# A change to a kernel

A Trainium2 kernel in Tile. Each change is traced through the code before it is run; then its result is given, and at the end why.

## The inputs

From the reference program:

~~~python
D_MODEL = 1024
BATCH = 1
SEQ = 512
DEPTH = 1
ROPE_THETA = 500000.0
EPS = 1e-6
Q_BLOCK = 128
D_FF = 2816
MLA_HEADS = 8
MLA_Q_RANK = 256
MLA_KV_RANK = 128
MLA_NOPE = 64
MLA_ROPE = 32
MLA_V = 64
MLA_WIDTH = MLA_HEADS * MLA_V
DIFF_HEADS = 4
DIFF_HEAD_DIM = 64
DIFF_ROT = DIFF_HEAD_DIM // 4
DIFF_WIDTH = DIFF_HEADS * 2 * DIFF_HEAD_DIM
IN_SPLITS = (MLA_Q_RANK, MLA_KV_RANK, MLA_ROPE, DIFF_WIDTH, DIFF_WIDTH, DIFF_WIDTH, D_MODEL, D_MODEL)
IN_COLS = sum(IN_SPLITS)
kernel_name = "hybrid_mla_diffattn_gated_macaron"
_first_inputs = setup_inputs
_narrow_inputs = setup_inputs
~~~

The reference program's inputs, by name, type and shape:

~~~text
x: float32 [1, 512, 1024]
positions: int32 [1, 512]
ffn1_norm: float32 [1, 1024]
ffn1_w_gate: float32 [1, 1024, 2816]
ffn1_w_up: float32 [1, 1024, 2816]
ffn1_w_down: float32 [1, 2816, 1024]
mix_norm: float32 [1, 1024]
w_in: float32 [1, 1024, 4000]
mla_q_norm: float32 [1, 256]
mla_w_uq: float32 [1, 256, 768]
mla_kv_norm: float32 [1, 128]
mla_w_ukv: float32 [1, 128, 1024]
diff_lam_q1: float32 [1, 64]
diff_lam_k1: float32 [1, 64]
diff_lam_q2: float32 [1, 64]
diff_lam_k2: float32 [1, 64]
diff_subln: float32 [1, 128]
w_proj_mla: float32 [1, 512, 1024]
w_proj_diff: float32 [1, 512, 1024]
w_out: float32 [1, 1024, 1024]
ffn2_norm: float32 [1, 1024]
ffn2_w_gate: float32 [1, 1024, 2816]
ffn2_w_up: float32 [1, 1024, 2816]
ffn2_w_down: float32 [1, 2816, 1024]
final_norm: float32 [1024]
~~~

## The kernel

This version passes the check below.

~~~python
import math
from contextlib import ExitStack
import concourse.bass as bass
import concourse.tile as tile
from concourse import mybir
from concourse._compat import with_exitstack
F32 = mybir.dt.float32
F32R = mybir.dt.float32r
I32 = mybir.dt.int32
AF = mybir.ActivationFunctionType
ALU = mybir.AluOpType
AX = mybir.AxisListType
P = 128
T = 512
NB = T // P
DM = 1024
KT = DM // P
FF = 2816
FT = FF // P
EPS = 1e-6
NH = 8
NOPE = 64
ROPE = 32
VD = 64
DH = 4
HD = 64
ROT = 16
MLA_SCALE = (NOPE + ROPE) ** -0.5
DIFF_SCALE = HD ** -0.5
LAM_INIT = 0.8 - 0.6 * math.exp(-0.3 * 0)
TWO_PI = 2.0 * math.pi
C1 = 6.28125
C2 = TWO_PI - C1
PI_LO = 3.1415925
MAGIC = 12582912.0
RSQRT_MAGIC = float(0x5F3759DF)
BIG = 1e30
BF16 = mybir.dt.bfloat16
EN = mybir.EngineType
WARM = 10
CUT = 448
MLA_LAG = 2
MLA_FILL = (2, 2, 3, 3)
DIFF_FILL = 3
def as_f32(ap):
    return ap.bitcast(F32)
@with_exitstack
def hybrid_layer_kernel(ctx: ExitStack, tc: tile.TileContext, x, positions,
                        ffn1_norm, ffn1_w_gate, ffn1_w_up, ffn1_w_down, mix_norm, w_in,
                        mla_q_norm, mla_w_uq, mla_kv_norm, mla_w_ukv,
                        diff_lam_q1, diff_lam_k1, diff_lam_q2, diff_lam_k2, diff_subln,
                        w_proj_mla, w_proj_diff, w_out,
                        ffn2_norm, ffn2_w_gate, ffn2_w_up, ffn2_w_down, final_norm,
                        rope_const, out):
    nc = tc.nc
    vec, act, pool, pe = nc.vector, nc.scalar, nc.gpsimd, nc.tensor
    const = ctx.enter_context(tc.tile_pool(name="const", bufs=1))
    small = ctx.enter_context(tc.tile_pool(name="small", bufs=4))
    wraw = ctx.enter_context(tc.tile_pool(name="wraw", bufs=2))
    wspl = ctx.enter_context(tc.tile_pool(name="wspl", bufs=3))
    psum = ctx.enter_context(tc.tile_pool(name="psum", bufs=2, space=bass.MemoryType.PSUM))
    BANKS = dict(gb=2, sc=3, tp=2, pv=1)
    def bank(tag="gb"):
        return psum.tile([P, T], F32, name="bank_" + tag, tag=tag, bufs=BANKS[tag])
    ident = const.tile([P, P], F32, name="ident")
    pool.memset(ident, 1.0)
    pool.affine_select(out=ident, in_=ident, compare_op=ALU.is_equal, fill=0.0, base=0,
                       pattern=[[-1, P]], channel_multiplier=1)
    ones = const.tile([P, 1], F32, name="ones")
    pool.memset(ones, 1.0)
    cmask = const.tile([P, T], F32, name="cmask")
    pool.memset(cmask, 0.0)
    pool.affine_select(out=cmask[:, T - P:T], in_=cmask[:, T - P:T], compare_op=ALU.is_ge, fill=-BIG,
                       base=0, pattern=[[-1, P]], channel_multiplier=1)
    def load(view, eng=None):
        _, a, b = view.shape
        t = wraw.tile([P, a, b], F32, name="raw", tag="raw")
        (eng or nc.sync).dma_start(out=t, in_=view)
        return t
    def split(src, eng=None):
        shape = list(src.shape)
        hi = wspl.tile(shape, F32R, name="whi", tag="whi")
        lo = wspl.tile(shape, F32R, name="wlo", tag="wlo")
        act.copy(hi, src)
        (eng or vec).tensor_tensor(out=lo, in0=src, in1=as_f32(hi), op=ALU.subtract)
        return hi, lo
    def kview(w, c0, c1):
        return w[0].rearrange("(a p) n -> p a n", p=P)[:, :, c0:c1]
    def mm3(ps, wh, wl, xh, xl, start, stop):
        pe.matmul(ps, wl, xh, start=start, stop=False)
        pe.matmul(ps, wh, xh, start=False, stop=False)
        pe.matmul(ps, wh, xl, start=False, stop=stop)
    def gemm(ps, whl, sel, xs):
        wh, wl = whl
        n = len(xs)
        for k, (xh, xl) in enumerate(xs):
            mm3(ps, sel(wh, k), sel(wl, k), xh, xl, k == 0, k == n - 1)
    def gemm_steps(ps, whl, sel, xs):
        wh, wl = whl
        n = len(xs)
        for k, (xh, xl) in enumerate(xs):
            mm3(ps, sel(wh, k), sel(wl, k), xh, xl, k == 0, k == n - 1)
            if k < n - 1:
                yield
    def kcols(w, k):
        return w[:, k, :]
    gain_groups = (((ffn1_norm, "ffn1", 8),),
                   ((mix_norm, "mix", 8), (ffn2_norm, "ffn2", 8), (mla_q_norm, "q", 2), (mla_kv_norm, "kv", 1),
                    (diff_subln, "sub", 1)))
    gains = {}
    def load_gains(where, group, eng):
        rows = sum(n for _, _, n in group)
        grow = where.tile([rows, P], F32, name="grow", tag=f"grow{rows}")
        r0 = 0
        for ap, name, n in group:
            eng.dma_start(out=grow[r0:r0 + n, :], in_=ap.rearrange("o (a p) -> (o a) p", p=P))
            r0 += n
        return grow
    def turn_gains(group, grow):
        rows = grow.shape[0]
        gc = const.tile([P, rows], F32, name="gc", tag=f"gc{rows}")
        ps = bank("pv")
        pe.transpose(ps[:, 0:rows], grow, ident[0:rows, 0:rows])
        vec.tensor_copy(gc, ps[:, 0:rows])
        r0 = 0
        for _, name, n in group:
            gains[name] = gc[:, r0:r0 + n]
            r0 += n
    def gain(name, k):
        return gains[name][:, k:k + 1]
    def rsqrt_cols(ssq, inv_n, n, name):
        v = small.tile([P, n], F32, name="rs_v")
        vec.tensor_scalar(out=v, in0=ssq, scalar1=inv_n, scalar2=EPS, op0=ALU.mult, op1=ALU.add)
        i = small.tile([P, n], I32, name="rs_i")
        vec.tensor_scalar(out=i, in0=v.bitcast(I32), scalar1=1, scalar2=None, op0=ALU.logical_shift_right)
        y = small.tile([P, n], F32, name=name, tag="rs_y")
        vec.tensor_scalar(out=y.bitcast(I32), in0=i, scalar1=-1.0, scalar2=RSQRT_MAGIC,
                          op0=ALU.mult, op1=ALU.add)
        h = small.tile([P, n], F32, name="rs_h")
        vec.tensor_scalar(out=h, in0=v, scalar1=-0.5, scalar2=None, op0=ALU.mult)
        for _ in range(3):
            t = small.tile([P, n], F32, name="rs_t")
            vec.tensor_tensor(out=t, in0=y, in1=y, op=ALU.mult)
            vec.tensor_tensor(out=t, in0=t, in1=h, op=ALU.mult)
            vec.scalar_tensor_tensor(out=y, in0=t, scalar=1.5, in1=y, op0=ALU.add, op1=ALU.mult)
        return y
    def bcast_cols(r):
        ps = bank("sc")
        for tb in range(NB):
            pe.matmul(ps[:, tb * P:(tb + 1) * P], r[:, tb:tb + 1].broadcast_to([P, P]), ident,
                      start=True, stop=True)
        return ps
    def ssq_cols(sq):
        ps = bank("sc")
        for tb in range(NB):
            pe.matmul(ps[:, tb:tb + 1], sq[:, tb * P:(tb + 1) * P], ones, start=True, stop=True)
        return ps[:, 0:NB]
    Rb = const.tile([P, T], F32, name="Rb")
    dram = ctx.enter_context(tc.tile_pool(name="dram", bufs=1, space=bass.MemoryType.DRAM))
    x1d = dram.tile([KT, P, T], F32, name="x1d")
    xg_stack = ExitStack()
    xgp = xg_stack.enter_context(tc.tile_pool(name="xgp", bufs=KT))
    ffn1_stack = ExitStack()
    xpool = ffn1_stack.enter_context(tc.tile_pool(name="xpool", bufs=1))
    work = ffn1_stack.enter_context(tc.tile_pool(name="work", bufs=2))
    xt = [xpool.tile([P, T], F32, name=f"xt{k}") for k in range(KT)]
    def gain_split(src, gain):
        xh = xgp.tile([P, T], F32R, name="xh", tag="xh")
        xl = xgp.tile([P, T], F32R, name="xl", tag="xl")
        act.activation(xh, src, AF.Copy, scale=gain)
        vec.scalar_tensor_tensor(out=xl, in0=src, scalar=gain, in1=as_f32(xh), op0=ALU.mult, op1=ALU.subtract)
        return xh, xl
    def set_R(r):
        ps = bcast_cols(r)
        vec.tensor_copy(Rb, ps)
    tbl = ExitStack()
    tcs = tbl.enter_context(tc.tile_pool(name="tcs", bufs=1, side="right"))
    tbl_a = ExitStack()
    tqk = tbl_a.enter_context(tc.tile_pool(name="tqk", bufs=1, side="right"))
    with tc.tile_pool(name="xnat", bufs=1) as xnp:
        xn = xnp.tile([P, NB, DM], F32, name="xn")
        xv = x[0].rearrange("(b p) d -> p b d", p=P)
        grow1 = load_gains(xnp, gain_groups[0], act)
        grow2 = load_gains(xnp, gain_groups[1], pool)
        early = []
        for c in range(4):
            cs = slice(c * 256, (c + 1) * 256)
            nc.sync.dma_start(out=xn[:, :, cs], in_=xv[:, :, cs])
            if c == 0:
                early.append(load(kview(ffn1_w_gate, 0, P)))
        early.append(load(kview(ffn1_w_up, 0, P)))
        warm = xnp.tile([P, T], BF16, name="warm")
        vec.memset(warm, 0.0)
        with tc.manual_schedule(engines={EN.PE, EN.Activation, EN.DVE}):
            ps_first = [bank(), bank()]
            first_w = [[xnp.tile([P, KT, P], F32R, name=f"first_{n}{j}") for n in ("hi", "lo")] for j in range(2)]
            xg = []
            tps = {}
            def turn(*ks):
                for k in ks:
                    ps = tps[k] = bank(("sc", "tp", "sc", "tp", "sc", "pv", "sc", "tp")[k])
                    for tb in range(NB):
                        pe.transpose(ps[:, tb * P:(tb + 1) * P], xn[:, tb, k * P:(k + 1) * P], ident)
            def first_gemm(j, *ks):
                wh, wl = first_w[j]
                for k in ks:
                    mm3(ps_first[j], wh[:, k, :], wl[:, k, :], xg[k][0], xg[k][1], k == 0, k == KT - 1)
            def split_x(*ks):
                for k in ks:
                    xg.append(gain_split(tps[k], gain("ffn1", k)))
            def split_w(j, halves=(0, 1)):
                wh, wl = first_w[j]
                for h in halves:
                    ks = slice(4 * h, 4 * h + 4)
                    act.copy(wh[:, ks, :], early[j][:, ks, :])
                    vec.tensor_tensor(out=wl[:, ks, :], in0=early[j][:, ks, :], in1=as_f32(wh[:, ks, :]),
                                      op=ALU.subtract)
            def keep_x(*ks):
                for k in ks:
                    act.copy(xt[k], tps[k])
            for _ in range(WARM):
                pe.matmul(ps_first[1], warm[:, 0:P], warm, start=True, stop=True)
            turn(0, 1)
            turn_gains(gain_groups[0], grow1)
            turn(2, 3)
            split_w(0, (0,))
            split_x(0, 1)
            split_w(0, (1,))
            first_gemm(0, 0, 1)
            split_x(2, 3)
            keep_x(0, 1)
            turn(4, 5)
            first_gemm(0, 2, 3)
            split_x(4, 5)
            keep_x(2, 3)
            split_w(1)
            turn(6, 7)
            first_gemm(0, 4, 5)
            split_x(6, 7)
            first_gemm(1, 0, 1, 2, 3)
            keep_x(4, 5, 6, 7)
            first_gemm(0, 6, 7)
            first_gemm(1, 4, 5, 6, 7)
            ssq = small.tile([P, NB], F32, name="ssq0")
            for tb in range(NB):
                junk = xnp.tile([P, DM], F32, name="junk", tag=f"junk{tb % 2}")
                if tb % 2:
                    act.activation(junk, xn[:, tb, :], AF.Square, accum_out=ssq[:, tb:tb + 1])
                else:
                    vec.tensor_tensor_reduce(out=junk, in0=xn[:, tb, :], in1=xn[:, tb, :], scale=1.0, scalar=0.0,
                                             op0=ALU.mult, op1=ALU.add, accum_out=ssq[:, tb:tb + 1])
            turn_gains(gain_groups[1], grow2)
        r0 = rsqrt_cols(ssq, 1.0 / DM, NB, "r0")
        subg = const.tile([P, 1], F32, name="subg")
        vec.tensor_scalar(out=subg, in0=gain("sub", 0), scalar1=1.0 - LAM_INIT, scalar2=None, op0=ALU.mult)
    def sumsq_add(work, acc, k, src):
        if k == 0:
            vec.tensor_tensor(out=acc, in0=src, in1=src, op=ALU.mult)
        else:
            sq = work.tile([P, T], F32, name="sq", tag="sq")
            act.activation(sq, src, AF.Square)
            vec.tensor_tensor(out=acc, in0=acc, in1=sq, op=ALU.add)
    def ffn_up(work, hp, w_gate, w_up, xg, r, first=None, extra=None):
        hs = []
        def finish(ps_g, ps_u):
            g = work.tile([P, T], F32, name="g", tag="g")
            u = work.tile([P, T], F32, name="u", tag="u")
            vec.tensor_tensor(out=g, in0=ps_g, in1=Rb, op=ALU.mult)
            act.activation(g, g, AF.Silu)
            vec.tensor_tensor(out=u, in0=ps_u, in1=Rb, op=ALU.mult)
            vec.scalar_tensor_tensor(out=g, in0=g, scalar=0.5, in1=u, op0=ALU.mult, op1=ALU.mult)
            hh = hp.tile([P, T], F32R, name="hh", tag="hh")
            hl = hp.tile([P, T], F32R, name="hl", tag="hl")
            act.copy(hh, g)
            vec.tensor_tensor(out=hl, in0=g, in1=as_f32(hh), op=ALU.subtract)
            hs.append((hh, hl))
        f = 0 if first is None else 1
        while f < FT:
            if extra is not None:
                extra(f)
            n = 1 if f % 2 else 2
            raw_g = load(kview(w_gate, f * P, (f + n) * P))
            raw_u = load(kview(w_up, f * P, (f + n) * P))
            for s in range(n):
                ps_g, ps_u = (bank("tp"), bank("sc")) if (f + s) % 2 else (bank(), bank())
                gemm(ps_g, split(raw_g[:, :, s * P:(s + 1) * P]), kcols, xg)
                if r is not None:
                    set_R(r)
                    r = None
                gemm(ps_u, split(raw_u[:, :, s * P:(s + 1) * P]), kcols, xg)
                if first is not None:
                    finish(*first)
                    first = None
                finish(ps_g, ps_u)
            f += n
        return hs
    rc = const.tile([P, 20], F32, name="rc")
    pool.dma_start(out=rc, in_=rope_const)
    tables = [(tqk if j < 3 else tcs).tile([P, T], F32, name=f"table{j}") for j in range(5)]
    t_even, t_odd, t_kr, t_cos, t_sin = tables
    def rope_table(f):
        j = f // 2 - 2
        if f % 2 or not 0 <= j < 5:
            return
        c = rc[:, 4 * j:4 * j + 4]
        t = tables[j]
        pos = work.tile([P, T], I32, name="pos", tag="sq")
        pool.dma_start(out=pos, in_=positions[0].partition_broadcast(P))
        a = work.tile([P, T], F32, name="ang", tag="g")
        kk = work.tile([P, T], F32, name="kk", tag="u")
        vec.tensor_copy(a, pos)
        vec.tensor_scalar(out=a, in0=a, scalar1=c[:, 0:1], scalar2=None, op0=ALU.mult)
        vec.tensor_scalar(out=kk, in0=a, scalar1=c[:, 1:2], scalar2=1.0 / TWO_PI, op0=ALU.add, op1=ALU.mult)
        vec.tensor_scalar(out=kk, in0=kk, scalar1=MAGIC, scalar2=None, op0=ALU.add)
        vec.tensor_scalar(out=kk, in0=kk, scalar1=MAGIC, scalar2=None, op0=ALU.subtract)
        vec.scalar_tensor_tensor(out=a, in0=kk, scalar=-C1, in1=a, op0=ALU.mult, op1=ALU.add)
        vec.scalar_tensor_tensor(out=a, in0=kk, scalar=-C2, in1=a, op0=ALU.mult, op1=ALU.add)
        vec.tensor_scalar(out=a, in0=a, scalar1=c[:, 1:2], scalar2=PI_LO, op0=ALU.add, op1=ALU.min)
        vec.tensor_scalar(out=a, in0=a, scalar1=-PI_LO, scalar2=None, op0=ALU.max)
        act.activation(t, a, AF.Sin)
        vec.tensor_scalar(out=t, in0=t, scalar1=c[:, 2:3], scalar2=c[:, 3:4], op0=ALU.mult, op1=ALU.add)
    with tc.tile_pool(name="h1", bufs=FT) as hp:
        hs = ffn_up(work, hp, ffn1_w_gate, ffn1_w_up, xg, r0, ps_first, rope_table)
        xg = []
        acc = work.tile([P, T], F32, name="acc", tag="u")
        wd = ffn1_w_down[0].rearrange("(a p) n -> p a n", p=P)
        for n2 in range(KT // 2):
            pss = [bank(), bank()]
            for f0, f1 in ((0, 8), (8, 16), (16, 22)):
                raw = load(wd[:, f0:f1, n2 * 256:(n2 + 1) * 256])
                for s in range(2):
                    wh, wl = split(raw[:, :, s * P:(s + 1) * P])
                    for f in range(f0, f1):
                        mm3(pss[s], wh[:, f - f0, :], wl[:, f - f0, :], hs[f][0], hs[f][1], f == 0, f == FT - 1)
            for s in range(2):
                k = n2 * 2 + s
                vec.tensor_tensor(out=xt[k], in0=xt[k], in1=pss[s], op=ALU.add)
                pool.dma_start(out=x1d[k], in_=xt[k])
                xg.append(gain_split(xt[k], gain("mix", k)))
                sumsq_add(work, acc, k, xt[k])
    r1 = rsqrt_cols(ssq_cols(acc), 1.0 / DM, NB, "r1")
    r1c = const.tile([P, NB], F32, name="r1c")
    vec.tensor_copy(r1c, r1)
    ffn1_stack.close()
    off = dict(cq=0, ckv=256, kr=384, dq=416, dk=928, dv=1440, gm=1952, gd=2976)
    mix = ExitStack()
    ymp = mix.enter_context(tc.tile_pool(name="ymp", bufs=NH // 2))
    ep = mix.enter_context(tc.tile_pool(name="ep", bufs=3))
    zp = mix.enter_context(tc.tile_pool(name="zp", bufs=2))
    qad = dram.tile([DH, 4, 64, T], F32, name="qad")
    kad = dram.tile([DH, 4, 64, T], F32, name="kad")
    kld = dram.tile([DH, P, T], F32, name="kld")
    gd_ = {nm: dram.tile([KT, P, T], F32, name=f"{nm}_d") for nm in ("gm", "gd")}
    dvd = dram.tile([P, DH, NB, 2, P], F32, name="dvd")
    mla = ExitStack()
    ml = mla.enter_context(tc.tile_pool(name="ml", bufs=1))
    lat = ExitStack()
    lt = lat.enter_context(tc.tile_pool(name="lt", bufs=1))
    tmp_stack = ExitStack()
    tp = tmp_stack.enter_context(tc.tile_pool(name="tp", bufs=1))
    def lat_norm(pss, gname, inv_n, name):
        hls = []
        sqa = ep.tile([P, T], F32, name="lsq", tag="e")
        for j, ps in enumerate(pss):
            z = ep.tile([P, T], F32, name="z", tag="e")
            vec.tensor_tensor(out=z, in0=ps, in1=Rb, op=ALU.mult)
            zh = lt.tile([P, T], F32R, name=f"{name}h{j}")
            zl = lt.tile([P, T], F32R, name=f"{name}l{j}")
            g = gain(gname, j)
            act.activation(zh, z, AF.Copy, scale=g)
            vec.scalar_tensor_tensor(out=zl, in0=z, scalar=g, in1=as_f32(zh), op0=ALU.mult, op1=ALU.subtract)
            hls.append((zh, zl))
            if j == 0:
                act.activation(sqa, z, AF.Square)
            else:
                act.activation(z, z, AF.Square)
                vec.tensor_tensor(out=sqa, in0=sqa, in1=z, op=ALU.add)
        return hls, rsqrt_cols(ssq_cols(sqa), inv_n, NB, f"r_{name}")
    raw = load(kview(w_in, 0, 256))
    ps_cq = [bank(), bank()]
    gemm(ps_cq[0], split(raw[:, :, 0:P]), kcols, xg)
    gemm(ps_cq[1], split(raw[:, :, P:2 * P]), kcols, xg)
    set_R(r1)
    raw = load(kview(w_in, 256, 416))
    ps_ckv = bank("tp")
    gemm(ps_ckv, split(raw[:, :, 0:P]), kcols, xg)
    cq, rq = lat_norm(ps_cq, "q", 1.0 / 256, "cq")
    wkr = tp.tile([P, KT, P], F32R, name="wkr")
    for d, s0, s1 in ((0, 0, 32), (32, 16, 32), (48, 0, 16)):
        n = s1 - s0
        src = raw[:, :, P + s0:P + s1]
        act.copy(wkr[:, :, d:d + n], src)
        vec.tensor_tensor(out=wkr[:, :, 64 + d:64 + d + n], in0=src, in1=as_f32(wkr[:, :, d:d + n]),
                          op=ALU.subtract)
    ps_k = bank("tp")
    for k in range(KT):
        pe.matmul(ps_k, wkr[:, k, :], xg[k][0], start=(k == 0), stop=False)
        pe.matmul(ps_k, wkr[:, k, :], xg[k][1], start=False, stop=(k == KT - 1))
    rq_ps = bcast_cols(rq)
    ckv, rkv = lat_norm([ps_ckv], "kv", 1.0 / 128, "ckv")
    ch, cl = ckv[0]
    for t in (t_even, t_odd):
        vec.tensor_tensor(out=t, in0=t, in1=rq_ps, op=ALU.mult)
    for t in (t_kr, t_cos, t_sin):
        vec.tensor_tensor(out=t, in0=t, in1=Rb, op=ALU.mult)
    rep = tp.tile([P, P], F32, name="rep")
    vec.tensor_copy(rep[:, 0:32], ident[:, 0:32])
    for j in range(1, 4):
        vec.tensor_tensor(out=rep[:, 0:32], in0=rep[:, 0:32], in1=ident[:, 32 * j:32 * j + 32], op=ALU.add)
    for j in range(1, 4):
        vec.tensor_copy(rep[:, 32 * j:32 * j + 32], rep[:, 0:32])
    krt = tp.tile([P, T], F32, name="krt")
    vec.tensor_tensor(out=krt, in0=ps_k, in1=t_kr, op=ALU.mult)
    ps_kr = bank("sc")
    pe.matmul(ps_kr, rep, krt, start=True, stop=True)
    kt_h = [ml.tile([P, T], F32R, name=f"kth{o}") for o in range(2)]
    kt_l = [ml.tile([P, T], F32R, name=f"ktl{o}") for o in range(2)]
    for o in range(2):
        rows = slice(64, 128) if o == 0 else slice(0, 64)
        act.copy(kt_h[o][rows, :], ps_kr[rows, :])
        vec.tensor_tensor(out=kt_l[o][rows, :], in0=ps_kr[rows, :], in1=as_f32(kt_h[o][rows, :]), op=ALU.subtract)
    pss = [bank(t) for t in ("gb", "gb", "tp", "pv")]
    dvv = w_in[0].rearrange("(a p) n -> p a n", p=P)[:, :, off["dv"]:off["dv"] + 512]
    for k4 in range(2):
        raw = load(dvv[:, 4 * k4:4 * k4 + 4, :])
        for k2 in range(2):
            wh, wl = split(raw[:, 2 * k2:2 * k2 + 2, :])
            for kk in range(2):
                k = 4 * k4 + 2 * k2 + kk
                for tb in range(NB):
                    ts = slice(tb * P, (tb + 1) * P)
                    xh, xl = xg[k][0][:, ts], xg[k][1][:, ts]
                    pe.matmul(pss[tb], xh, wl[:, kk, :], start=(k == 0), stop=False)
                    pe.matmul(pss[tb], xh, wh[:, kk, :], start=False, stop=False)
                    pe.matmul(pss[tb], xl, wh[:, kk, :], start=False, stop=(k == KT - 1))
    rkvb = lt.tile([P, T], F32, name="rkvb")
    vec.tensor_copy(rkvb, bcast_cols(rkv))
    lamv = tp.tile([P, 4, HD], F32, name="lamv")
    for j, ap in enumerate((diff_lam_q1, diff_lam_k1, diff_lam_q2, diff_lam_k2)):
        pool.dma_start(out=lamv[:, j, :], in_=ap[0].partition_broadcast(P))
    nlam = const.tile([P, 1], F32, name="nlam")
    lsum = small.tile([P, 2], F32, name="lsum")
    for j in range(2):
        lj = small.tile([P, HD], F32, name="lj", bufs=1)
        vec.tensor_tensor(out=lj, in0=lamv[:, 2 * j, :], in1=lamv[:, 2 * j + 1, :], op=ALU.mult)
        vec.tensor_reduce(out=lsum[:, j:j + 1], in_=lj, axis=AX.X, op=ALU.add)
    act.activation(lsum, lsum, AF.Exp)
    vec.tensor_tensor(out=nlam, in0=lsum[:, 0:1], in1=lsum[:, 1:2], op=ALU.subtract)
    vec.tensor_scalar(out=nlam, in0=nlam, scalar1=-1.0, scalar2=-LAM_INIT, op0=ALU.mult, op1=ALU.add)
    for tb in range(NB):
        vh = zp.tile([P, T], F32R, name="vh", tag="zh")
        vl = zp.tile([P, T], F32R, name="vl", tag="zl")
        act.activation(vh, pss[tb], AF.Copy, scale=r1c[:, tb:tb + 1])
        vec.scalar_tensor_tensor(out=vl, in0=pss[tb], scalar=r1c[:, tb:tb + 1], in1=as_f32(vh),
                                 op0=ALU.mult, op1=ALU.subtract)
        nc.sync.dma_start(out=dvd[:, :, tb, 0, :], in_=as_f32(vh).rearrange("p (h c) -> p h c", c=P))
        nc.sync.dma_start(out=dvd[:, :, tb, 1, :], in_=as_f32(vl).rearrange("p (h c) -> p h c", c=P))
    tmp_stack.close()
    rawq = wraw.tile([P, 2, NH, NOPE + ROPE], F32, name="rawq", tag="raw")
    nc.sync.dma_start(out=rawq, in_=mla_w_uq[0].rearrange("(a p) (h c) -> p a h c", p=P, c=NOPE + ROPE))
    uqh = [wspl.tile([P, NH, P], F32R, name="whi", tag="whi") for _ in range(2)]
    uql = [wspl.tile([P, NH, P], F32R, name="wlo", tag="wlo") for _ in range(2)]
    even = ((0, 0, 96), (96, 80, 96), (112, 64, 80))
    odd = ((64, 0, 64), (32, 64, 96), (0, 80, 96), (16, 64, 80))
    for a in range(2):
        for o, cs in ((0, even), (1, odd)):
            for d, s0, s1 in cs:
                dh = uqh[a][:, o::2, d:d + s1 - s0]
                src = rawq[:, a, o::2, s0:s1]
                act.copy(dh, src)
                vec.tensor_tensor(out=uql[a][:, o::2, d:d + s1 - s0], in0=src, in1=as_f32(dh), op=ALU.subtract)
    qf = []
    for h in range(NH):
        ps = bank(("gb", "sc")[h % 2])
        for a in range(2):
            mm3(ps, uqh[a][:, h, :], uql[a][:, h, :], cq[a][0], cq[a][1], a == 0, a == 1)
        q = ml.tile([P, T], F32, name=f"qf{h}")
        vec.tensor_tensor(out=q, in0=ps, in1=(t_even, t_odd)[h % 2], op=ALU.mult)
        qf.append(q)
    rawkv = wraw.tile([P, NH, P], F32, name="rawkv", tag="raw")
    nc.sync.dma_start(out=rawkv, in_=mla_w_ukv[0].rearrange("p (h c) -> p h c", c=P))
    kvh = wspl.tile([P, 2, NH, NOPE], F32R, name="whi", tag="whi")
    kvl = wspl.tile([P, 2, NH, NOPE], F32R, name="wlo", tag="wlo")
    src = rawkv.rearrange("p h (g c) -> p g h c", g=2)
    act.copy(kvh, src)
    vec.tensor_tensor(out=kvl, in0=src, in1=as_f32(kvh), op=ALU.subtract)
    kf = []
    for pr in range(NH // 2):
        ps = bank(("gb", "sc")[pr % 2])
        sel = slice(2 * pr, 2 * pr + 2)
        mm3(ps, kvh[:, 0, sel, :].rearrange("p h c -> p (h c)"), kvl[:, 0, sel, :].rearrange("p h c -> p (h c)"),
            ch, cl, True, True)
        k = ml.tile([P, T], F32, name=f"kf{pr}")
        vec.tensor_tensor(out=k, in0=ps, in1=rkvb, op=ALU.mult)
        kf.append(k)
    vt = ml.tile([P, NB, NH // 2, 2, P], F32R, name="vt")
    for tb in range(NB):
        ps = bank(("tp", "tp", "pv", "gb")[tb])
        ts = slice(tb * P, (tb + 1) * P)
        pe.matmul(ps, ch[:, ts], kvl[:, 1], start=True, stop=False)
        pe.matmul(ps, ch[:, ts], kvh[:, 1], start=False, stop=False)
        pe.matmul(ps, cl[:, ts], kvh[:, 1], start=False, stop=True)
        pv = ps.rearrange("p (a o c) -> p a o c", o=2, c=VD)
        for o in range(2):
            hi = vt[:, tb, :, o, o * 64:o * 64 + 64]
            lo = vt[:, tb, :, o, 64 - o * 64:128 - o * 64]
            act.activation(hi, pv[:, :, o, :], AF.Copy, scale=rkv[:, tb:tb + 1])
            vec.scalar_tensor_tensor(out=lo, in0=pv[:, :, o, :], scalar=rkv[:, tb:tb + 1], in1=as_f32(hi),
                                     op0=ALU.mult, op1=ALU.subtract)
    lat.close()
    tbl_a.close()
    def softmax_block(ps, i, scale, nmax, den):
        n = (i + 1) * P
        e = ep.tile([P, T], F32, name="e", tag="e")
        vec.tensor_tensor_reduce(out=ps[:, 0:n], in0=ps[:, 0:n], in1=cmask[:, T - n:T], op0=ALU.add, op1=ALU.min,
                                 scale=-scale, scalar=3e38, accum_out=nmax)
        act.activation(e[:, 0:n], ps[:, 0:n], AF.Exp, bias=nmax, scale=-1.0, accum_out=den)
        return e
    def make_gates(nm, n2):
        raw = load(kview(w_in, off[nm] + n2 * 256, off[nm] + (n2 + 1) * 256))
        for s in range(2):
            yield
            ps = bank()
            yield from gemm_steps(ps, split(raw[:, :, s * P:(s + 1) * P], pool if nm == "gm" else vec), kcols, xg)
            g = zp.tile([P, T], F32, name="gate", tag="z")
            vec.tensor_tensor(out=g, in0=ps, in1=Rb, op=ALU.mult)
            act.activation(g, g, AF.Tanh, scale=0.5)
            nc.sync.dma_start(out=gd_[nm][n2 * 2 + s], in_=g)
    sws = [zp.tile([P, T], F32, name=f"sw{j}", bufs=1) for j in range(2)]
    for t in sws:
        pool.memset(t, 0.0)
    def diff_qk(h):
        for j, nm in enumerate(("dq", "dk")):
            yield
            raw = load(kview(w_in, off[nm] + h * P, off[nm] + (h + 1) * P))
            ps = bank()
            yield from gemm_steps(ps, split(raw), kcols, xg)
            zr = zp.tile([P, T], F32, name="zr", bufs=1)
            act.copy(zr, ps)
            sw = sws[j]
            for r in (0, 64):
                nc.sync.dma_start(out=sw[r:r + 8, :], in_=zr[r + 8:r + 16, :])
                nc.sync.dma_start(out=sw[r + 8:r + 16, :], in_=zr[r:r + 8, :])
            z = zp.tile([P, T], F32, name="z")
            vec.tensor_tensor(out=z, in0=ps, in1=t_cos, op=ALU.mult)
            vec.tensor_tensor(out=sw, in0=sw, in1=t_sin, op=ALU.mult)
            vec.tensor_tensor(out=z, in0=z, in1=sw, op=ALU.add)
            zh = zp.tile([P, T], F32R, name="zh", tag="zh")
            zl = zp.tile([P, T], F32R, name="zl", tag="zl")
            act.copy(zh, z)
            vec.tensor_tensor(out=zl, in0=z, in1=as_f32(zh), op=ALU.subtract)
            hi = [as_f32(zh[64 * u:64 * u + 64, :]) for u in range(2)]
            if nm == "dq":
                for u in range(2):
                    nc.sync.dma_start(out=qad[h, 3 * u], in_=hi[u])
                nc.sync.dma_start(out=qad[h, 1:3].rearrange("s r t -> (s r) t"), in_=as_f32(zl))
            else:
                for u in range(4):
                    nc.sync.dma_start(out=kad[h, u], in_=hi[u // 2])
                nc.sync.dma_start(out=kld[h], in_=as_f32(zl))
    jobs = [diff_qk(0), make_gates("gm", 0), diff_qk(1), make_gates("gm", 1), make_gates("gm", 2), make_gates("gm", 3)]
    stream = (u for job in jobs for u in job)
    def fill(n=1):
        for _ in range(n):
            if next(stream, "end") == "end":
                return
    ptp = mla.enter_context(tc.tile_pool(name="ptp", bufs=2))
    ym = []
    qhl, pts, yfs = {}, {}, {}
    def mla_prepare(h):
        pr, o = divmod(h, 2)
        rows = slice(o * 64, o * 64 + 64)
        act.copy(kt_h[o][rows, :], kf[pr][rows, :])
        vec.tensor_tensor(out=kt_l[o][rows, :], in0=kf[pr][rows, :], in1=as_f32(kt_h[o][rows, :]), op=ALU.subtract)
        qh = ptp.tile([P, T], F32R, name="qh", tag="qh")
        ql = ptp.tile([P, T], F32R, name="ql", tag="ql")
        act.copy(qh, qf[h])
        vec.tensor_tensor(out=ql, in0=qf[h], in1=as_f32(qh), op=ALU.subtract)
        qhl[h] = qh, ql
    def mla_scores(h, i):
        o = h % 2
        qh, ql = qhl[h]
        n = (i + 1) * P
        qs = slice(i * P, (i + 1) * P)
        ps = bank("sc")
        mm3(ps[:, 0:n], qh[:, qs], ql[:, qs], kt_h[o][:, 0:n], kt_l[o][:, 0:n], True, True)
        st = small.tile([P, 3], F32, name="st", tag="st", bufs=8)
        e = softmax_block(ps, i, MLA_SCALE, st[:, 0:1], st[:, 1:2])
        vec.reciprocal(st[:, 2:3], st[:, 1:2])
        vec.tensor_scalar(out=e[:, 0:n], in0=e[:, 0:n], scalar1=st[:, 2:3], scalar2=None, op0=ALU.mult)
        return e
    def mla_turn(h, i, e):
        if i == 0:
            pts[h] = [ptp.tile([P, 13, P], F32R, name=n, tag=n) for n in ("pth", "ptl")]
        pth, ptl = pts[h]
        ps = bank("tp")
        for j in range(i + 1):
            pe.transpose(ps[:, j * P:(j + 1) * P], e[:, j * P:(j + 1) * P], ident)
        pv = ps[:, 0:(i + 1) * P].rearrange("p (j c) -> p j c", c=P)
        blocks = slice(i, i + 3 * i + 1, 3)
        act.copy(pth[:, blocks, :], pv)
        vec.tensor_tensor(out=ptl[:, blocks, :], in0=pv, in1=as_f32(pth[:, blocks, :]), op=ALU.subtract)
    def mla_values(h):
        pr, o = divmod(h, 2)
        pth, ptl = pts.pop(h)
        if o == 0:
            yfs[pr] = ptp.tile([P, T], F32, name="yf", tag="yf", bufs=1)
        yf = yfs[pr]
        ps = bank("pv")
        for j in range(NB):
            qs = slice(j * P, T)
            ks = slice(4 * j, 3 * j + NB)
            pe.matmul(ps[:, qs], vt[:, j, pr, o, :], pth[:, ks, :], start=(j == 0), stop=False)
            pe.matmul(ps[:, qs], vt[:, j, pr, o, :], ptl[:, ks, :], start=False, stop=(j == NB - 1))
        hi, lo = slice(o * 64, o * 64 + 64), slice(64 - o * 64, 128 - o * 64)
        act.copy(yf[hi, :], ps[lo, :])
        vec.tensor_tensor(out=yf[hi, :], in0=ps[hi, :], in1=yf[hi, :], op=ALU.add)
        if o:
            yh = ymp.tile([P, T], F32R, name="ymh", tag="ymh")
            yl = ymp.tile([P, T], F32R, name="yml", tag="yml")
            act.copy(yh, yf)
            vec.tensor_tensor(out=yl, in0=yf, in1=as_f32(yh), op=ALU.subtract)
            ym.append((yh, yl))
    steps = [(h, i) for h in range(NH) for i in range(NB)]
    mla_prepare(0)
    es = {}
    for k in range(len(steps) + MLA_LAG + 2):
        if k < len(steps):
            h, i = steps[k]
            es[k] = mla_scores(h, i)
            if i == 1 and h + 1 < NH:
                mla_prepare(h + 1)
        b = k - MLA_LAG
        if 0 <= b < len(steps):
            mla_turn(*steps[b], es.pop(b))
        c = b - 1
        if c >= 0 and c % NB == NB - 1 and c < len(steps):
            mla_values(c // NB)
        fill(MLA_FILL[k % 4])
    mla.close()
    fill(1000)
    gp = mix.enter_context(tc.tile_pool(name="gp", bufs=1))
    df_stack = ExitStack()
    df = df_stack.enter_context(tc.tile_pool(name="df", bufs=2))
    yd = []
    jobs = [diff_qk(2), make_gates("gd", 0), diff_qk(3), make_gates("gd", 1), make_gates("gd", 2), make_gates("gd", 3)]
    stream = (u for job in jobs for u in job)
    heads = {}
    def diff_load(h):
        qa = df.tile([P, 2, T], F32R, name="qa")
        ka = df.tile([P, 2, T], F32R, name="ka")
        kl = df.tile([P, T], F32R, name="kl")
        dv = df.tile([P, NB, 2 * P], F32R, name="dv")
        act.dma_start(out=as_f32(qa), in_=qad[h].rearrange("(s a) r t -> (a r) s t", s=2))
        act.dma_start(out=as_f32(ka), in_=kad[h].rearrange("(s a) r t -> (a r) s t", s=2))
        act.dma_start(out=as_f32(kl), in_=kld[h])
        act.dma_start(out=as_f32(dv), in_=dvd[:, h].rearrange("p b u c -> p b (u c)"))
        heads[h] = qa, ka, kl, dv, df.tile([P, NB, P], F32, name="o4"), small.tile([P, 8, NB], F32, name="hst", bufs=2)
    def diff_scores(h, i):
        qa, ka, kl, _, _, hst = heads[h]
        n = (i + 1) * P
        qs = slice(i * P, (i + 1) * P)
        es = []
        for s in range(2):
            rs = slice(s * 64, s * 64 + 64)
            ps = bank("sc")
            pe.matmul(ps[:, 0:n], qa[:, s, qs], ka[:, s, 0:n], start=True, stop=False)
            pe.matmul(ps[:, 0:n], qa[rs, s, qs], kl[rs, 0:n], start=False, stop=True)
            es.append(softmax_block(ps, i, DIFF_SCALE, hst[:, s, i:i + 1], hst[:, 2 + s, i:i + 1]))
            fill(DIFF_FILL)
        e1, e2 = es
        c = hst[:, 4, i:i + 1]
        vec.reciprocal(c, hst[:, 3, i:i + 1])
        vec.tensor_scalar(out=c, in0=c, scalar1=hst[:, 2, i:i + 1], scalar2=nlam, op0=ALU.mult, op1=ALU.mult)
        vec.scalar_tensor_tensor(out=e1[:, 0:n], in0=e2[:, 0:n], scalar=c, in1=e1[:, 0:n], op0=ALU.mult, op1=ALU.add)
        return e1
    def diff_turn(i, e):
        n = (i + 1) * P
        pt = [df.tile([P, T], F32R, name=f"pt{s}") for s in range(2)]
        ps = bank("tp")
        for j in range(i + 1):
            pe.transpose(ps[:, j * P:(j + 1) * P], e[:, j * P:(j + 1) * P], ident)
        act.copy(pt[0][:, 0:n], ps[:, 0:n])
        vec.tensor_tensor(out=pt[1][:, 0:n], in0=ps[:, 0:n], in1=as_f32(pt[0][:, 0:n]), op=ALU.subtract)
        return pt
    def diff_values(h, i, pt):
        _, _, _, dv, o4, hst = heads[h]
        ps = bank("pv")
        for j in range(i + 1):
            for s in range(2):
                pe.matmul(ps[:, 0:2 * P], pt[s][:, j * P:(j + 1) * P], dv[:, j, :],
                          start=(j == 0 and s == 0), stop=(j == i and s == 1))
        o = o4[:, i, :]
        act.copy(o, ps[:, P:2 * P])
        vec.tensor_tensor(out=o, in0=ps[:, 0:P], in1=o, op=ALU.add)
        osq = df.tile([P, P], F32, name="osq")
        act.activation(osq, o, AF.Square, accum_out=hst[:, 5, i:i + 1])
    def diff_finish(h):
        _, _, _, _, o4, hst = heads.pop(h)
        r1_ = hst[:, 6, :]
        vec.reciprocal(r1_, hst[:, 2, :])
        vec.tensor_tensor(out=hst[:, 7, :], in0=r1_, in1=r1_, op=ALU.mult)
        vec.tensor_tensor(out=hst[:, 7, :], in0=hst[:, 7, :], in1=hst[:, 5, :], op=ALU.mult)
        rn = rsqrt_cols(hst[:, 7, :], 1.0 / (2 * HD), NB, "r_o")
        vec.tensor_tensor(out=rn, in0=rn, in1=r1_, op=ALU.mult)
        for i in range(NB):
            vec.tensor_scalar(out=o4[:, i, :], in0=o4[:, i, :], scalar1=rn[:, i:i + 1], scalar2=None, op0=ALU.mult)
        return o4
    def diff_out(h, o4):
        yps = bank("tp")
        for i in range(NB):
            pe.transpose(yps[:, i * P:(i + 1) * P], o4[:, i, :], ident)
        yh = gp.tile([P, T], F32R, name=f"ydh{h}")
        yl = gp.tile([P, T], F32R, name=f"ydl{h}")
        act.activation(yh, yps, AF.Copy, scale=subg)
        vec.scalar_tensor_tensor(out=yl, in0=yps, scalar=subg, in1=as_f32(yh), op0=ALU.mult, op1=ALU.subtract)
        yd.append((yh, yl))
    diff_load(0)
    steps = [(h, i) for h in range(DH) for i in range(NB)]
    pend = {}
    for k in range(len(steps) + 7):
        if k < len(steps):
            h, i = steps[k]
            if i == 1 and h + 1 < DH:
                diff_load(h + 1)
            pend["e", k] = diff_scores(h, i)
        if 0 <= k - 1 < len(steps):
            pend["pt", k - 1] = diff_turn(steps[k - 1][1], pend.pop(("e", k - 1)))
        if 0 <= k - 2 < len(steps):
            diff_values(*steps[k - 2], pend.pop(("pt", k - 2)))
        h, i = divmod(k - 3, NB)
        if i == NB - 1 and 0 <= h < DH:
            pend["o", h] = diff_finish(h)
        h, i = divmod(k - 6, NB)
        if i == NB - 1 and 0 <= h < DH:
            diff_out(h, pend.pop(("o", h)))
    fill(1000)
    sums = [gp.tile([P, T], F32, name=f"sum{n}") for n in range(KT)]
    def project(wp, ys, nm, n2):
        raw = load(kview(wp, n2 * 256, (n2 + 1) * 256))
        for s in range(2):
            ps = bank()
            gemm(ps, split(raw[:, :, s * P:(s + 1) * P]), kcols, ys)
            n = n2 * 2 + s
            g = gp.tile([P, T], F32, name="gate", bufs=3)
            act.dma_start(out=g, in_=gd_[nm][n])
            if nm == "gm":
                vec.scalar_tensor_tensor(out=sums[n], in0=g, scalar=1.0, in1=ps, op0=ALU.add, op1=ALU.mult)
            else:
                vec.scalar_tensor_tensor(out=g, in0=g, scalar=1.0, in1=ps, op0=ALU.add, op1=ALU.mult)
                vec.tensor_tensor(out=sums[n], in0=sums[n], in1=g, op=ALU.add)
    for n2 in range(KT // 2):
        project(w_proj_mla, ym, "gm", n2)
    df_stack.close()
    tbl.close()
    mg = []
    mgs = ExitStack()
    x2p = ctx.enter_context(tc.tile_pool(name="x2p", bufs=1, side="right"))
    x2n = x2p.tile([P, NB, DM], F32, name="x2n")
    mgp = mgs.enter_context(tc.tile_pool(name="mgp", bufs=KT, side="right"))
    for n2 in range(KT // 2):
        project(w_proj_diff, yd, "gd", n2)
        for n in (2 * n2, 2 * n2 + 1):
            g = sums[n]
            mh = mgp.tile([P, T], F32R, name="mh")
            ml_ = mgp.tile([P, T], F32R, name="ml")
            act.copy(mh, g)
            vec.tensor_tensor(out=ml_, in0=g, in1=as_f32(mh), op=ALU.subtract)
            mg.append((mh, ml_))
    mix.close()
    xr = mgs.enter_context(tc.tile_pool(name="xr", bufs=3))
    acc = xr.tile([P, T], F32, name="acc2", bufs=1)
    xg = []
    def turn_x2(k, xk):
        ps = bank("tp")
        for tb in range(NB):
            pe.transpose(ps[:, tb * P:(tb + 1) * P], xk[:, tb * P:(tb + 1) * P], ident)
        act.copy(x2n[:, :, k * P:(k + 1) * P], ps.rearrange("p (b c) -> p b c", c=P))
    last = None
    for n2 in range(KT // 2):
        raw = load(kview(w_out, n2 * 256, (n2 + 1) * 256))
        for s in range(2):
            k = n2 * 2 + s
            xk = xr.tile([P, T], F32, name="xk")
            act.dma_start(out=xk, in_=x1d[k])
            ps = bank()
            gemm(ps, split(raw[:, :, s * P:(s + 1) * P]), kcols, mg)
            if last:
                turn_x2(*last)
            vec.scalar_tensor_tensor(out=xk, in0=ps, scalar=0.5, in1=xk, op0=ALU.mult, op1=ALU.add)
            xg.append(gain_split(xk, gain("ffn2", k)))
            sumsq_add(xr, acc, k, xk)
            last = k, xk
    r2 = rsqrt_cols(ssq_cols(acc), 1.0 / DM, NB, "r2")
    turn_x2(*last)
    mgs.close()
    hp = ctx.enter_context(tc.tile_pool(name="h2", bufs=FT, side="right"))
    wk = ExitStack()
    hs = ffn_up(wk.enter_context(tc.tile_pool(name="work2", bufs=2)), hp, ffn2_w_gate, ffn2_w_up, xg, r2)
    wk.close()
    xg_stack.close()
    fin = ctx.enter_context(tc.tile_pool(name="fin", bufs=1))
    gfin = fin.tile([P, DM], F32, name="gfin")
    pool.dma_start(out=gfin, in_=final_norm.partition_broadcast(P))
    wd = ffn2_w_down[0].rearrange("(a p) n -> p a n", p=P)
    pss = [[bank(a), bank(b)] for a, b in (("sc", "sc"), ("sc", "tp"), ("tp", "pv"), ("gb", "gb"))]
    def down(tb, f, wh, wl, c0, c1):
        hh, hl = hs[f]
        ts, cs = slice(tb * P, (tb + 1) * P), slice(c0, c1)
        ps = pss[tb][c0 // T][:, c0 % T:(c1 - 1) % T + 1]
        first = f == 0 and c0 % T == 0
        pe.matmul(ps, hh[:, ts], wl[:, cs], start=first, stop=False)
        pe.matmul(ps, hh[:, ts], wh[:, cs], start=False, stop=False)
        pe.matmul(ps, hl[:, ts], wh[:, cs], start=False, stop=(f == FT - 1))
    NLAST = 4
    last = []
    for f2 in range(FT // 2):
        raw = load(wd[:, 2 * f2:2 * f2 + 2, :])
        for s in range(2):
            f = 2 * f2 + s
            if f < FT - NLAST:
                wh, wl = split(raw[:, s, :])
                for tb in range(NB):
                    down(tb, f, wh, wl, 0, T)
                    down(tb, f, wh, wl, T, DM)
            else:
                wh = fin.tile([P, DM], F32R, name=f"lwh{f}")
                wl = fin.tile([P, DM], F32R, name=f"lwl{f}")
                act.copy(wh, raw[:, s, :])
                vec.tensor_tensor(out=wl, in0=raw[:, s, :], in1=as_f32(wh), op=ALU.subtract)
                last.append((f, wh, wl))
    gx = fin.tile([P, DM], F32, name="gx")
    eps = fin.tile([P, 1], F32, name="eps")
    pool.memset(eps, EPS)
    for tb in range(NB):
        xo = x2n[:, tb, :]
        end = tb == NB - 1
        m0, m1, v, hv, sd, y, t = [fin.tile([P, 1], F32, name=f"fs{j}", bufs=2) for j in range(7)]
        for j, m in enumerate((m0, m1)):
            cs = slice(j * T, (j + 1) * T)
            for f, wh, wl in last:
                down(tb, f, wh, wl, j * T, (j + 1) * T)
            vec.tensor_tensor(out=xo[:, cs], in0=xo[:, cs], in1=pss[tb][j], op=ALU.add)
            junk = fin.tile([P, T], F32, name="junk", bufs=2)
            act.activation(junk, xo[:, cs], AF.Square, accum_out=m)
            if end:
                (pool if j else vec).tensor_tensor(out=gx[:, cs], in0=xo[:, cs], in1=gfin[:, cs], op=ALU.mult)
            if j == 0:
                act.activation(m0, m0, AF.Identity, scale=1.0 / DM, bias=eps)
        act.activation(sd, m1, AF.Sqrt, scale=1.0 / DM, bias=m0)
        vec.tensor_scalar(out=v, in0=m1, scalar1=1.0 / DM, scalar2=m0, op0=ALU.mult, op1=ALU.add)
        vec.reciprocal(y, sd)
        vec.tensor_scalar(out=hv, in0=v, scalar1=-0.5, scalar2=None, op0=ALU.mult)
        vec.tensor_scalar(out=t, in0=y, scalar1=y, scalar2=hv, op0=ALU.mult, op1=ALU.mult)
        vec.tensor_scalar(out=y, in0=t, scalar1=1.5, scalar2=y, op0=ALU.add, op1=ALU.mult)
        rows = slice(tb * P, (tb + 1) * P)
        if end:
            act.activation(xo[:, 0:CUT], gx[:, 0:CUT], AF.Copy, scale=y)
            vec.tensor_scalar(out=xo[:, CUT:], in0=gx[:, CUT:], scalar1=y, scalar2=None, op0=ALU.mult)
            act.dma_start(out=out[0, rows, 0:CUT], in_=xo[:, 0:CUT])
            nc.sync.dma_start(out=out[0, rows, CUT:], in_=xo[:, CUT:])
        else:
            act.activation(xo, xo, AF.Copy, scale=y)
            pool.tensor_tensor(out=xo, in0=xo, in1=gfin, op=ALU.mult)
            nc.sync.dma_start(out=out[0, rows, :], in_=xo)
_INS = ['x', 'positions', 'ffn1_norm', 'ffn1_w_gate', 'ffn1_w_up', 'ffn1_w_down', 'mix_norm', 'w_in',
        'mla_q_norm', 'mla_w_uq', 'mla_kv_norm', 'mla_w_ukv', 'diff_lam_q1', 'diff_lam_k1', 'diff_lam_q2',
        'diff_lam_k2', 'diff_subln', 'w_proj_mla', 'w_proj_diff', 'w_out', 'ffn2_norm', 'ffn2_w_gate',
        'ffn2_w_up', 'ffn2_w_down', 'final_norm']
_OUTS = [((1, T, DM), 'float32')]
def _rope_const():
    import numpy as np
    def freqs(rot):
        return np.power(5e5, -2.0 * np.arange(rot // 2) / rot)
    def rows(kinds):
        c = np.zeros((P, 4), np.float64)
        c[:, 3] = 0.0
        for p, (kind, f) in enumerate(kinds):
            if kind == "one":
                c[p] = (0, 0, 0, 1)
            elif kind == "zero":
                c[p] = (0, 0, 0, 0)
            elif kind == "cos":
                c[p] = (f, math.pi / 2, 1, 0)
            else:
                c[p] = (f, 0, 1, 0)
        return c
    f32_, f16_ = freqs(ROPE), freqs(ROT)
    one = [("one", 0)]
    cos32 = [("cos", f) for f in f32_] * 2
    sin32 = [("sin", -f) for f in f32_] + [("sin", f) for f in f32_]
    dcos = [("cos", f) for f in f16_] * 2 + one * (HD - ROT)
    dsin = [("sin", -f) for f in f16_] + [("sin", f) for f in f16_] + [("zero", 0)] * (HD - ROT)
    ts = (one * 64 + cos32 + sin32, sin32 + cos32 + one * 64, (cos32 + sin32) * 2, dcos * 2, dsin * 2)
    return np.ascontiguousarray(np.concatenate([rows(t) for t in ts], axis=1).astype(np.float32))
def kernel(**inputs):
    import numpy as _np
    import concourse.bacc as _bacc
    import concourse.tile as _tile
    from concourse.bass_utils import run_bass_kernel_spmd as _run
    nc = _bacc.Bacc("TRN2", target_bir_lowering=False, num_devices=1)
    arrays, args = {}, []
    feeds = [(n, _np.ascontiguousarray(inputs[n])) for n in _INS] + [("rope_const", _rope_const())]
    for name, a in feeds:
        arrays[f"in_{name}_dram"] = a
        args.append(nc.dram_tensor(f"in_{name}_dram", a.shape, mybir.dt.from_np(a.dtype), kind="ExternalInput").ap())
    for i, (shape, dtype) in enumerate(_OUTS):
        dt = mybir.dt.from_np(_np.dtype(dtype))
        args.append(nc.dram_tensor(f"out_{i}_dram", shape, dt, kind="ExternalOutput").ap())
    with _tile.TileContext(nc) as tc:
        hybrid_layer_kernel(tc, *args)
    r = _run(nc, [arrays], core_ids=[0])
    return r.results[0]["out_0_dram"]
~~~

## The check

Each version is built for the chip and then run in the instruction-level simulator with its race detector on. The run must end, and the outputs must be finite and agree with the reference within bounds. A version can fail by a data race, a semaphore race, a deadlock, NaN or inf, wrong values, a read of memory that it has not written, or a refusal by the build. The simulator fills memory that was never written with NaN and refuses most reads of bytes that still belong to an earlier tile. Tile gives a tile its slot at its first write; tiles of one tag take their slots in the order in which the code first writes them, while other ready work may be reordered; a deadlock over slots is found when the kernel is built. The race detector takes semaphore waits and drains, with what follows from them, as order. Queue order serves between TensorE's matmuls and transposes, except in the row-tile case below; on another engine it does not order a compute instruction's write after an earlier compute instruction's read, whatever the distance. It also counts as data races, when nothing orders them, two engines on one PSUM bank and 32-partition quadrant, reads included; two matmuls from different row tiles of one tiling mode into one bank and quadrant; and two Pool instructions in which different Q7 cores both read or both write the same 16 partitions, the cores being counted from each operand's start partition. A wait on an engine's compute instruction covers its earlier compute instructions. Most reads of SBUF or PSUM bytes last written under another tensor's name are refused, padding included.

## Change 1, to the kernel above

~~~diff
--- before.py
+++ after.py
@@ -37,11 +37,11 @@
 BIG = 1e30
 BF16 = mybir.dt.bfloat16
 EN = mybir.EngineType
-WARM = 10
+WARM = 8
 CUT = 448
-MLA_LAG = 2
+MLA_LAG = 3
 MLA_FILL = (2, 2, 3, 3)
-DIFF_FILL = 3
+DIFF_FILL = (2, 2, 3, 4)
 def as_f32(ap):
     return ap.bitcast(F32)
 @with_exitstack
@@ -667,7 +667,7 @@
             pe.matmul(ps[:, 0:n], qa[:, s, qs], ka[:, s, 0:n], start=True, stop=False)
             pe.matmul(ps[:, 0:n], qa[rs, s, qs], kl[rs, 0:n], start=False, stop=True)
             es.append(softmax_block(ps, i, DIFF_SCALE, hst[:, s, i:i + 1], hst[:, 2 + s, i:i + 1]))
-            fill(DIFF_FILL)
+            fill(DIFF_FILL[i])
         e1, e2 = es
         c = hst[:, 4, i:i + 1]
         vec.reciprocal(c, hst[:, 3, i:i + 1])
~~~

### Trace

1. The diff, hunk by hunk.
 - `WARM` 10 to 8: count of warm-up matmuls into `ps_first[1]`, tag `gb`.
 - `MLA_LAG` 2 to 3: distance between `mla_scores` and `mla_turn`; touches `es`, tag `e` of `ep` (bufs=3), the trip count and `MLA_FILL[k % 4]`.
 - `DIFF_FILL` 3 to `(2, 2, 3, 4)`, with `fill(DIFF_FILL[i])`: pacing of the generator that emits `diff_qk(2)`, gates and `diff_qk(3)`; touches the DRAM tiles `qad`, `kad`, `kld`.

2. `WARM`. Each warm matmul is `pe.matmul(ps_first[1], warm[:, 0:P], warm, start=True, stop=True)`. Does anything need ten of them? The real group in that bank opens in `first_gemm(1, 0, ...)` with `k == 0` as start, which clears the written-bits of the bank and overwrites. `warm` is set by `vec.memset(warm, 0.0)`. Eight serve as well as ten; closed.

3. `MLA_LAG`, loop ends. `range(32 + 3 + 2)` gives k = 0..36. Turn b = k - 3 covers 0..31 at k = 3..34. Values run at c = k - 4 = 3, 7, ..., 31, the last at k = 35. Every `es` entry is popped and every head reaches `mla_values`. `pts[h]` is made at turn (h, 0), and head h's values are emitted before turn (h+1, 1), so two `pth` slots suffice.

4. `MLA_LAG`, slots of tag `e`. Trip 3 emits `mla_scores` for k = 3, whose `act.activation(e[:, 0:n], ...)` first-writes a fourth `e`, ahead in code of `mla_turn(*steps[0], es.pop(0))`. With three slots, does e3 wait for a read that waits for it? The slot is taken at that first write, so e3 needs the transposes of e0. Those need the normalised e0, `ident` and a `tp` bank. The `tp` banks are freed by `act.copy(pth...)` and the subtract of earlier turns, none of which uses e3. Other ready work may be reordered past the waiting Exp, so no cycle appears. Middle trip k = 16: e16 waits for turn 13, which needs `tp` banks of turns 11 and 12 and head 3's `pth`; head 1's values came at c = 7. The `sc` bank of step k stays held until its Exp, but turns do not use `sc`. The lookahead is lost rather than the order; no failure is shown here.

5. `MLA_FILL` trips: 37 instead of 36, and `fill(1000)` after `mla.close()` drains the remainder. `qad[0..1]`, `kad[0..1]`, `kld[0..1]` are therefore all emitted before `diff_load(0)`. Closed.

6. `DIFF_FILL[i]`: i runs 0..3 and the tuple has four entries, so indexing is legal. Each trip calls fill twice, once per `s`, giving 4, 4, 6, 8 steps: 22 per head against the earlier 24.

7. Does each `diff_qk(h)` finish emitting before `diff_load(h)` reads its DRAM? One `diff_qk` yields, per j, once at the top plus seven times in `gemm_steps` (`if k < n - 1: yield` with n = 8): 8 per j, 16 in all. The stores come after the last yield, so they need the following `next`. `make_gates` also yields 2 x 8 = 16. In the new stream `diff_qk(2)` owns yields 1..16, gates 17..32, `diff_qk(3)` 33..48. Completion needs 17 steps for head 2 and 49 for head 3.

8. `diff_load(2)` is emitted at k = 5 (h = 1, i = 1), before that trip's scores. Steps taken: 22 + 4 = 26, at least 17. Closed.

9. `diff_load(3)` is emitted at k = 9 (h = 2, i = 1), again before `diff_scores`. Steps taken in k = 0..8: 22 + 22 + 4 = 48. One more is needed. Step 48 stops after k = 6 of the `dk` gemm; the last mm3, the rotation and `nc.sync.dma_start(out=kad[h, u], ...)` and `out=kld[h]` are not emitted. The old pacing gave 9 x 6 = 54, which covers 49.

10. Could dependency tracking repair this? `act.dma_start(out=as_f32(ka), in_=kad[h]...)` and the load of `kld[h]` precede the h = 3 stores in code, so the store is a write after a read and is placed after the load. `qad[3]` is written in j = 0 and is fine; `kad[3]` and `kld[3]` have no earlier writer anywhere. The loads take never-written DRAM, which holds NaN, into `ka` and `kl`, and the head 3 scores would use it.

11. Weighing. The `e` slots only cost overlap; `WARM` is harmless. The one-step shortfall before `diff_load(3)` holds on every schedule, as it is fixed by emission order. The forecast is a read of never-written memory in `kad[3]` and `kld[3]`; NaN in the scores would be its consequence.

Verdict before the run: it reads memory that it has not written, or goes out of bounds (chance of passing: 3 in 100).

### Result

The version produced NaN or inf.

~~~text
NonfiniteError: kad_2662 has 131072 nan elements, 100%
~~~

## Trying a fix

Steps 9 and 10 found this fault. The message names `kad`, and its 131072 elements, 100% NaN, equal 4 x 64 x 512: one head's block, `kad[3]`. The repair must supply at least 49 steps before `diff_load(3)`, while `DIFF_FILL` stays graded by block.

~~~diff
--- before.py
+++ after.py
@@ -42,5 +42,5 @@
 MLA_LAG = 3
 MLA_FILL = (2, 2, 3, 3)
-DIFF_FILL = (2, 2, 3, 4)
+DIFF_FILL = (2, 3, 3, 4)
 def as_f32(ap):
     return ap.bitcast(F32)
~~~

Each head now advances the stream by 2 x 12 = 24 steps. Trips k = 0..8 take 24 + 24 + 4 = 52, above 49, so the `kad[3]` and `kld[3]` stores come before their loads in code. Head 2 has 28 against 17. No tile, bank or space is added. The remaining risk is a fault that the NaN hid, such as a race from `MLA_LAG` = 3, and the trace gives no sign of one. Chance of passing: 93 in 100.

The patched version passed the check.

The run confirms that 52 steps before `diff_load(3)` are enough for this check; the patched version was not run on a chip. The patch cures the fault by emission order: with the stores first in code, Tile makes the loads wait for them, and the patch writes no wait itself. It gives up the 2 at the second entry of `DIFF_FILL`, so each head draws 24 steps, as before the change. The margin is three steps, and nothing in `diff_load` enforces it. No run tested `WARM` or `MLA_LAG` alone.

## Why change 1 failed

The deciding rule comes from the code, with the check's NaN fill: a load emitted before its only writer reads old bytes, since a store emitted later can only be placed behind it. In the passing kernel `DIFF_FILL = 3` protected these lines, with five steps to spare. A chip would load stale DRAM for head 3's keys and give wrong values (not run).

The trace in hindsight. Steps 7 and 9 decided it. Recounted, these hold, as do 26 against 17 for head 2, 54 in the old pacing and 37 trips against 36.

The message reports the NaN on `kad` itself, so the scores named in step 11 were not needed to expose it.

Step 4 is wrong in one detail: tag `tp` has two banks, so turn 13 needs only the one that turn 11 frees, not that of turn 12 as well. Its conclusion stands, for in plain code order turn 13's transposes wait on nothing from e16's Exp onwards. The patched version keeps `MLA_LAG = 3` and `WARM = 8` and passes, so neither value fails this check with the patch in place. It also emits the stores to `kld[3]` in time.

To carry over. When a change alters how many generator steps are drawn per trip, count the `next` calls made before each load and compare them with all the yields that the stream makes before its producer's last store, those of the jobs ahead included, plus one.
